# A change to a kernel

A Trainium2 kernel in raw Bass. Each change is traced through the code before it is run; then its result is given, and at the end why.

## The inputs

From the reference program:

~~~python
D_MODEL = 1024
BATCH = 1
SEQ = 512
DEPTH = 1
D_A = D_MODEL
CONV_A_WIDTH = 3
D_R = (D_MODEL * 5) // 4
N_RG_BLOCKS = 10
RG_BLOCK = D_R // N_RG_BLOCKS
CONV_R_WIDTH = 4
RG_C = 8.0
SPLITS = (D_A, 2 * D_A, 3 * D_A, 3 * D_A + D_R, 3 * D_A + 2 * D_R, 3 * D_A + 2 * D_R + D_MODEL)
D_IN = 3 * D_A + 2 * D_R + 2 * D_MODEL
N_EXPERTS = 16
N_GROUPS = 4
EXPERTS_PER_GROUP = N_EXPERTS // N_GROUPS
TOP_K = 2
D_FF_EXPERT = D_MODEL // 2
DN_ALPHA = (2.0 * DEPTH) ** 0.25
DN_BETA = (8.0 * DEPTH) ** -0.25
LN_EPS = 1e-5
kernel_name = 'hybrid_conv_rglru_grouped_moe_deepnorm'
_drawn_inputs = setup_inputs
def setup_inputs(seed: int = 0) -> dict:
    key = jax.random.key(seed)
    ks = jax.random.split(key, 24)
    def nrm(k, shape, scale):
        return jax.random.normal(k, shape, jnp.float32) * scale
    u = jax.random.uniform(ks[10], (DEPTH, D_R), jnp.float32, minval=0.9, maxval=0.999)
    p = u ** (1.0 / RG_C)
    rg_lambda = jnp.log(p) - jnp.log1p(-p)
    return {
        'x': nrm(ks[0], (BATCH, SEQ, D_MODEL), 1.0),
        'w_in': nrm(ks[1], (DEPTH, D_MODEL, D_IN), D_MODEL ** -0.5),
        'conv_a_w': nrm(ks[2], (DEPTH, CONV_A_WIDTH, D_A), CONV_A_WIDTH ** -0.5),
        'w_branch_a': nrm(ks[3], (DEPTH, D_A, D_MODEL), DN_BETA * D_A ** -0.5),
        'conv_r_w': nrm(ks[4], (DEPTH, CONV_R_WIDTH, D_R), CONV_R_WIDTH ** -0.5),
        'conv_r_b': nrm(ks[5], (DEPTH, D_R), 0.01),
        'w_rg_a': nrm(ks[6], (DEPTH, N_RG_BLOCKS, RG_BLOCK, RG_BLOCK), RG_BLOCK ** -0.5),
        'b_rg_a': nrm(ks[7], (DEPTH, N_RG_BLOCKS, RG_BLOCK), 0.01),
        'w_rg_x': nrm(ks[8], (DEPTH, N_RG_BLOCKS, RG_BLOCK, RG_BLOCK), RG_BLOCK ** -0.5),
        'b_rg_x': nrm(ks[9], (DEPTH, N_RG_BLOCKS, RG_BLOCK), 0.01),
        'rg_lambda': rg_lambda,
        'w_branch_r': nrm(ks[11], (DEPTH, D_R, D_MODEL), DN_BETA * D_R ** -0.5),
        'w_out': nrm(ks[12], (DEPTH, D_MODEL, D_MODEL), DN_BETA * D_MODEL ** -0.5),
        'ln1_g': 1.0 + nrm(ks[13], (DEPTH, D_MODEL), 0.02),
        'ln1_b': nrm(ks[14], (DEPTH, D_MODEL), 0.02),
        'w_router': nrm(ks[15], (D_MODEL, N_EXPERTS), D_MODEL ** -0.5),
        'b_router': nrm(ks[16], (N_EXPERTS,), 0.01),
        'w_exp_gate': nrm(ks[17], (DEPTH, N_EXPERTS, D_MODEL, D_FF_EXPERT), D_MODEL ** -0.5),
        'w_exp_up': nrm(ks[18], (DEPTH, N_EXPERTS, D_MODEL, D_FF_EXPERT), D_MODEL ** -0.5),
        'w_exp_down': nrm(ks[19], (DEPTH, N_EXPERTS, D_FF_EXPERT, D_MODEL), DN_BETA * D_FF_EXPERT ** -0.5),
        'ln2_g': 1.0 + nrm(ks[20], (DEPTH, D_MODEL), 0.02),
        'ln2_b': nrm(ks[21], (DEPTH, D_MODEL), 0.02),
    }
def setup_inputs(seed=0):
    import zlib
    import numpy as np
    out = dict(_drawn_inputs(seed))
    spreads = {}
    factors = {'b_rg_a': 84.043, 'b_rg_x': 32.393, 'ln2_g': 25.722, 'ln2_b': 23.947, 'conv_r_b': 2.717}
    for name, (base, spread) in spreads.items():
        noise = np.random.default_rng([zlib.crc32(name.encode()), seed]).standard_normal(out[name].shape)
        drawn = base * np.exp(spread * noise) if base else spread * noise
        out[name] = __import__('jax').numpy.asarray(drawn.astype(out[name].dtype))
    for name, factor in factors.items():
        out[name] = (out[name] * factor).astype(out[name].dtype)
    return out
~~~

## The kernel

This version passes the check below. Parts that the changes do not touch are left out, as marked.

~~~python
from contextlib import ExitStack
import concourse.bass as bass
from concourse import mybir
P = 128
F32 = mybir.dt.float32
F32R = mybir.dt.float32r
BF16 = mybir.dt.bfloat16
I32 = mybir.dt.int32
U32 = mybir.dt.uint32
ACT = mybir.ActivationFunctionType
ALU = mybir.AluOpType
AX = mybir.AxisListType.X
# ... lines 13 to 19 left out
        self.eng, self.sem, self.n = eng, sem, 0
    def link(self, ins):
        ins.then_inc(self.sem, 1)
        self.n = self.n + 1
        self.eng.wait_ge(self.sem, self.n)
# ... lines 25 to 30 left out
def trunk_moe(nc, x, w_in, conv_a_w, w_branch_a, conv_r_w, conv_r_b, w_rg_a, b_rg_a, w_rg_x, b_rg_x,
              rg_lambda, w_branch_r, w_out, ln1_g, ln1_b, w_router, b_router,
              w_exp_gate, w_exp_up, w_exp_down, ln2_g, ln2_b, out):
    _, S, D = x.shape
    DR = conv_r_b.shape[1]
    NE, DF = w_exp_gate.shape[1], w_exp_gate.shape[3]
    GRP = 4
    NG = NE // GRP
    KD, KR, KF = D // P, DR // P, DF // P
    TT = S // P
    ALPHA = 2.0 ** 0.25
    BLOCKS = NE + (2 * S - 1) // (P + 1)
    ROWS = 2 * S
# ... lines 44 to 59 left out
    out2 = out.rearrange("a s d -> (a s) d")
# ... lines 61 to 65 left out
    ys = nc.dram_tensor("ys", (ROWS + P, D), F32, kind="Internal").ap()
    tab = nc.dram_tensor("tab", (BLOCKS * P, 3), I32, kind="Internal").ap()
    with ExitStack() as ctx:
        base = (nc.sbuf_base + 31) // 32 * 32
        def at(name, kib, shape, dt=F32):
            return nc.alloc_sbuf_tensor_at(name, shape, dt, offset=base + int(kib * KIB))
        def sem(name):
            return ctx.enter_context(nc.semaphore(name))
# ... lines 74 to 100 left out
        x1 = at("x1", 186, [P, TT, D])
        ident = at("ident", 202, [P, P])
        before = at("before", 202.5, [P, P])
# ... lines 104 to 113 left out
        slots = at("slots", 206.25, [P, P], BF16)
        pick = at("pick", 206.5, [P, 2, TT, 3], I32)
        lists = at("lists", 206.625, [P, BLOCKS, 3], I32)
# ... lines 117 to 120 left out
        keys = at("keys", 205.3125, [P, 3, TT])
# ... lines 122 to 137 left out
        o_hi = [at(f"o_hi{h}", o, [P, KD, S], F32R) for h, o in enumerate([76, 106])]
        o_lo = [at(f"o_lo{h}", o, [P, KD, S], F32R) for h, o in enumerate([0, 122])]
        st1 = at("st1", 207, [P, TT, 20])
        est = [at(f"est{s}", o, [P, 4, DF]) for s, o in enumerate([16, 24, 32, 40, 106, 114])]
        ehi = [at(f"ehi{s}", o, [P, 4, DF], F32R) for s, o in enumerate([48, 64, 76, 0, 122, 170])]
        elo = [at(f"elo{s}", o, [P, 4, DF], F32R) for s, o in enumerate([56, 96, 84, 8, 130, 178])]
        xe = [at("xe0", 138, [P, D]), at("xe1", 92, [P, D])]
# ... lines 145 to 147 left out
        xe1_lo = at("xe1_lo", 166, [P, KD, P], F32R)
        sg = at("sg", 150, [P, DF])
        hb = at("hb", 152, [P, DF])
        hT_hi = at("hT_hi", 154, [P, KF, P], F32R)
        hT_lo = at("hT_lo", 156, [P, KF, P], F32R)
        yb = [at("yb0", 158, [P, D]), at("yb1", 72, [P, D])]
# ... lines 154 to 163 stand in the diff
        ps6 = [psC[0][:, 0, :], psC[0][:, 1, :], psC[1][:, 0, :], psC[1][:, 1, :], psB[0], psB[1]]
        logit_ps = [psB[0][:, t * NE:(t + 1) * NE] for t in range(TT - 1)] + [psB[1][:, 0:NE]]
        pick_ps = [None, psC[1][:, 0, :], psC[1][:, 1, :]]
        out_ps = [pairs[3], pairs[0], pairs[1], pairs[2]]
        x_landed = [sem(f"x_landed{t}") for t in range(TT)]
        sp_step = sem("sp_step")
# ... lines 170 to 250 left out
        e_landed = [sem(f"e_landed{s}") for s in range(6)]
        gu_hi = sem("gu_hi")
        gu_lo = sem("gu_lo")
        gu_used = sem("gu_used")
        d_hi = sem("d_hi")
        d_lo = sem("d_lo")
        d_used = sem("d_used")
# ... lines 258 to 267 left out
        h_t = sem("h_t")
        h_h = sem("h_h")
        h_l = sem("h_l")
        y_evac = sem("y_evac")
        y_stored = [sem(f"y_stored{p}") for p in range(2)]
        more_stored = sem("more_stored")
        ys_zeroed = sem("ys_zeroed")
# ... lines 275 to 280 stand in the diff
        out_ready = sem("out_ready")
        stored = sem("stored")
        C_CA = lambda k, j: k * KD + j
        C_CR = lambda k, j: 3 * KD + k * KR + j
        C_CB = 3 * KD + 4 * KR
        C_BA, C_BX, C_LAM = C_CB + KR, C_CB + 2 * KR, C_CB + 3 * KR
# ... lines 287 to 290 left out
        def load_expert(sp, b, s, expert=None, again=False):
            if again or b > 0:
                if s < 4:
                    sp.wait_ge(gu_lo, b * 4 + (s - 3))
                else:
                    sp.wait_ge(d_lo, b * 2 + (s - 5))
            if expert is not None:
                sp.wait_ge(gu_lo, 4 * NE)
# ... lines 299 to 308 left out
            sp.dma_start(est[s][:], src).then_inc(e_landed[s], 16)
        @block.sync
        def _(sp):
            def load_x(t):
                sp.dma_start(x1[:, t, :], x2[t * P:(t + 1) * P, :]).then_inc(x_landed[t], 16)
# ... lines 314 to 318 left out
            def part(view, c0, j):
# ... lines 320 to 382 left out
            for q, v in enumerate((ln1_g, ln1_b)):
                sp.dma_start(ln1_gb[q][:], v.to_broadcast([P, D])).then_inc(ln1_landed, 16)
# ... lines 385 to 389 left out
            for t in range(TT - 1):
                sp.wait_ge(x1_done, t + 1)
                sp.dma_start(x1d[t * P:(t + 1) * P, :], x1[:, t, :]).then_inc(x1_stored, 16)
# ... lines 393 to 398 left out
            sp.dma_start(x1d[S - P:S, :], x1[:, TT - 1, :]).then_inc(x1_stored, 16)
            for s in range(4):
                load_expert(sp, 2, s)
            for s in range(4, 6):
                load_expert(sp, 1, s)
            with sp.Fori(3, NE) as b:
                for s in range(4):
                    load_expert(sp, b, s, again=True)
                for s in (4, 5):
# ... lines 408 to 432 stand in the diff
            nc.gpsimd.memset(ones[:], 1.0).then_inc(pool_step, 1)
            nc.gpsimd.memset(zero[:], 0.0).then_inc(pool_step, 1)
            nc.gpsimd.iota(iota_e[:], pattern=[[1, NE]], base=0, channel_multiplier=0,
                           allow_small_or_imprecise_dtypes=True).then_inc(pool_step, 1)
            nc.gpsimd.iota(slots[:], pattern=[[1, P]], base=0, channel_multiplier=0,
                           allow_small_or_imprecise_dtypes=True).then_inc(pool_step, 1)
            pool.wait_ge(pool_step, 4)
            nc.gpsimd.affine_select(out=ident[:], in_=ones[:], compare_op=ALU.is_equal, fill=0.0,
# ... lines 441 to 454 left out
            for q, row in enumerate((S, ROWS)):
# ... lines 456 to 462 left out
            for n in range(2 * TT):
                pool.wait_ge(tile_done, 21 + n)
                pool.dma_start(ys[n * P:(n + 1) * P, :], zero[:]).then_inc(ys_zeroed, 16)
            pool.wait_ge(tab_cleared, 16)
            pool.wait_ge(trash_zeroed, 16)
            pool.wait_ge(ys_zeroed, 16 * 2 * TT)
            def gather(b, idx):
                pool.indirect_dma_start(out=xe[b % 2][:], out_offset=None, in_=x1d,
                                        in_offset=bass.IndirectOffsetOnAxis(ap=idx, axis=0),
                                        bounds_check=S - 1, oob_is_err=False).then_inc(xe_landed[b % 2], 16)
            def scatter(b, idx):
# ... lines 474 to 480 stand in the diff
                gather(e, pick0[:, e:e + 1])
            pool.wait_ge(dest_done, 1)
            for n in range(2):
                for t in range(TT):
                    pool.indirect_dma_start(
                        out=tab, out_offset=bass.IndirectOffsetOnAxis(ap=dest[:, n, t:t + 1], axis=0),
                        in_=pick[:, n, t, :], in_offset=None).then_inc(scat, 16)
            pool.wait_ge(scat, 16 * 2 * TT)
            pool.dma_start(lists[:], tab.rearrange("(b p) w -> p b w", p=P)).then_inc(lists_landed, 16)
            pool.wait_ge(lists_landed, 16)
            for b in range(3, NE):
                pool.wait_ge(xe_t, b - 1)
# ... lines 493 to 500 stand in the diff
                with pool.Fori(0, more) as i:
                    pool.wait_ge(more_stored, i * 16 + 16)
                    pool.wait_ge(xe_t, i + NE)
                    pool.dma_start(cur[:], tab[ds(i * P + NE * P, P), :]).then_inc(cur_landed, 16)
                    pool.wait_ge(cur_landed, i * 16 + 16)
                    pool.sem_inc(pool_step, 1)
                    pool.indirect_dma_start(out=xe[0][:], out_offset=None, in_=x1d,
                                            in_offset=bass.IndirectOffsetOnAxis(ap=cur[:, 0:1].bitcast(U32), axis=0)
                                            ).then_inc(more_landed, 16)
                    pool.wait_ge(y_evac, i * 2 + (2 * NE + 2))
                    pool.sem_inc(pool_step, 1)
# ... lines 512 to 520 stand in the diff
                pe.wait_ge(x_landed[t], 16)
                if t >= 2:
                    pe.wait_ge(xt_lo, t - 1)
                for k in range(KD):
                    mm = pe.transpose(psC[t % 2][:, k // 4, (k % 4) * P:(k % 4 + 1) * P],
                                      x1[:, t, k * P:(k + 1) * P], ident[:])
                mm.then_inc(xt_t, 1)
            def early_warm(n):
                for _ in range(n):
                    pe.matmul(psB[1][:, 0:P], ones[:], ones[:], start=True, stop=True)
            def first_half(ks):
                m_hi, m_lo = (buf[:, :, 0:SH] for buf in (xT_hi, xT_lo))
                for k in ks:
                    pe.matmul(psA[0][:, 0:SH], whi[0][:, k, :], m_hi[:, k, :], start=(k == 0), stop=False)
                    pe.matmul(psA[0][:, 0:SH], whi[0][:, k, :], m_lo[:, k, :], start=False, stop=False)
                    pe.matmul(psA[0][:, 0:SH], wlo[0][:, k, :], m_hi[:, k, :], start=False, stop=(k == KD - 1))
# ... lines 537 to 550 left out
            pe.transpose(psB[0][:, 0:NROW], rows[0:NROW, :], ident[0:NROW, 0:NROW]).then_inc(chan_t, 1)
            def product(bank, stat, moving, K, ready=None):
                (s_hi, s_lo), (m_hi, m_lo) = stat, moving
                for k in range(K):
# ... lines 555 to 558 left out
                    mm = pe.matmul(bank, s_lo[:, k, :], m_hi[:, k, :], start=False, stop=(k == K - 1))
# ... lines 560 to 567 left out
            def rg(j, p, first=False):
# ... lines 569 to 572 left out
                for n in range(2):
                    pe.matmul(psB[n], rg_hi[p][:, n, :], xc_hi[:], start=True, stop=False)
                    pe.matmul(psB[n], rg_hi[p][:, n, :], xc_lo[:], start=False, stop=False)
                    mm = pe.matmul(psB[n], rg_lo[p][:, n, :], xc_hi[:], start=False, stop=True)
                mm.then_inc(rg_done, 1)
# ... lines 578 to 625 left out
            def out_tile(h, t, between={}):
# ... lines 627 to 629 left out
                for k in range(KD):
# ... lines 631 to 639 left out
                    mm = pe.matmul(out_ps[t][:, h, :], mg_hi[:, k, cols], o_lo[h][:, k, :], start=False,
                                   stop=(k == KD - 1))
                mm.then_inc(o_done, 1)
            def r_back(t, h):
                pe.wait_ge(r_done, h * TT + t + 1)
                for k in range(4 * h, 4 * h + 4):
                    mm = pe.transpose(out_ps[t][:, h, (k % 4) * P:(k % 4 + 1) * P],
# ... lines 647 to 654 left out
            def router_part(t, ks):
                for k in ks:
                    mm = pe.matmul(logit_ps[t], x1T[:, t, k, :], wr[:, k, :],
# ... lines 658 to 691 left out
            for q in range(TT):
                mm = pe.matmul(psB[1][:, TT * NE:(TT + 1) * NE], ones_b[:], sel[:, q, :],
                               start=(q == 0), stop=(q == TT - 1))
            mm.then_inc(pos_done, 1)
            def rows_t(b, p, landed, count):
                pe.wait_ge(landed, count)
                if not (isinstance(b, int) and b == 0):
                    pe.wait_ge(xe_l, b)
                for k in range(KD):
                    mm = pe.transpose(psC[0][:, k // 4, (k % 4) * P:(k % 4 + 1) * P],
                                      xe[p][:].rearrange("p (c k) -> p k c", k=KD)[:, k, :], ident[:])
                mm.then_inc(xe_t, 1)
            def gate_up(b, first=False, parts=range(4), rows=None):
                x_hi, x_lo = rows or (xe_hi, xe_lo)
                if not first:
                    pe.wait_ge(xe_l, b + 1)
                for s in parts:
                    if first and s < 2:
                        pe.wait_ge((x0_l, xe_l)[s], 1)
                    if s % 2 == 0 and not first:
                        pe.wait_ge((silu_done, h_done)[s // 2], b)
                    pe.wait_ge(gu_lo, b * 4 + (s + 1))
                    for k in range(4):
                        q = 4 * (s % 2) + k
                        pe.matmul(psA[s // 2], x_hi[:, q, :], ehi[s][:, k, :], start=(q == 0), stop=False)
                        pe.matmul(psA[s // 2], x_hi[:, q, :], elo[s][:, k, :], start=False, stop=False)
                        mm = pe.matmul(psA[s // 2], x_lo[:, q, :], ehi[s][:, k, :], start=False,
                                       stop=(q == KD - 1))
                    mm.then_inc(gu_used, 1)
            def hidden_t(b, first=False):
                pe.wait_ge(h_done, b + 1)
                if not first:
                    pe.wait_ge(h_l, b)
                for k in range(KF):
# ... lines 726 to 736 stand in the diff
                        for n in range(2):
                            at_k = 2 * q + n
                            pe.matmul(psB[n], hT_hi[:, k, :], ehi[4 + s][:, at_k, :], start=(k == 0), stop=False)
                            pe.matmul(psB[n], hT_hi[:, k, :], elo[4 + s][:, at_k, :], start=False, stop=False)
                            mm = pe.matmul(psB[n], hT_lo[:, k, :], ehi[4 + s][:, at_k, :], start=False,
                                           stop=(k == KF - 1))
                    mm.then_inc(d_used, 1)
            def picks(e):
                for q in range(TT):
                    mm = pe.matmul(pick_ps[e][:, 0:2], chosen_by[:, e - 1, q, :], tokid[:, q, :],
                                   start=(q == 0), stop=(q == TT - 1))
                mm.then_inc(pick_t, 1)
            warm(6, psB[0])
            pe.wait_ge(x1_done, TT - 1)
            pe.wait_ge(x1_half, 1)
            for k in range(KD):
                if k == 4:
                    pe.wait_ge(x1_done, TT)
                for t in range(TT):
                    if k == 0:
                        pe.wait_ge(first_done, t + 1)
                    mm = pe.matmul(psC[0][:, k // 4, (k % 4) * P:(k % 4 + 1) * P], x1[:, t, k * P:(k + 1) * P],
                                   first_by[:, t, :], start=(t == 0), stop=(t == TT - 1))
                if k == 3:
                    mm.then_inc(x0_t, 1)
                    pe.wait_ge(by_done, 1)
                    picks(1)
            mm.then_inc(xe_t, 1)
            gate_up(0, first=True, parts=range(1))
            pe.wait_ge(by_done, 2)
            picks(2)
            gate_up(0, first=True, parts=range(1, 2))
            rows_t(1, 1, xe_landed[1], 16)
            gate_up(0, first=True, parts=range(2, 4))
            gate_up(1, parts=range(2), rows=(xe1_hi, xe1_lo))
            hidden_t(0, first=True)
            gate_up(1, parts=range(2, 4), rows=(xe1_hi, xe1_lo))
            rows_t(2, 0, xe_landed[0], 16)
            down(0, first=True)
            hidden_t(1)
            def turn(b, p, landed, count):
                gate_up(b)
                rows_t(b + 1, p, landed, count)
                down(b - 1)
                hidden_t(b)
            with pe.Fori(1, NE // 2 - 1) as i:
# ... lines 783 to 815 stand in the diff
                mm.then_inc(sum_done, 1)
        @block.scalar
        def _(act):
            A = nc.scalar.activation
            def hi(N, p, K=KD, first=False):
                n, half = N
                act.wait_ge(w_landed[p], half * 16 + 16)
                if not first:
                    act.wait_ge(tile_done, n - 1)
                A(whi[p][:, 0:K, :], wst[p][:, 0:K, :], ACT.Copy).then_inc(w_hi, 1)
            for t in range(TT):
                act.wait_ge(xt_t, t + 1)
                A(xT_hi[:, :, t * P:(t + 1) * P], psC[t % 2][:].rearrange("p a (b c) -> p (a b) c", c=P),
                  ACT.Copy).then_inc(xt_hi, 1)
# ... lines 830 to 833 left out
            A(decay[:, 1, :], chan[:, C_LAM:C_LAM + KR], ACT.Abs).then_inc(decay_act, 1)
            act.wait_ge(decay_act, 1)
            A(decay[:, 2, :], decay[:, 1, :], ACT.Exp, scale=-1.0).then_inc(decay_act, 1)
            def conv_start(j, p, first=False):
# ... lines 838 to 840 left out
                A(xc[p][:], psA[p], ACT.Identity, bias=_col(chan, C_CB, j),
                  scale=_col(chan, C_CR(3, 0), j)).then_inc(xc_start, 1)
            def rg_round(j, p, first=False):
                j, half = j
                act.wait_ge(rg_landed[p], half * 32 + 32)
                if not first:
                    act.wait_ge(rg_done, j - 1)
                A(rg_hi[p][:], rg_st[p][:], ACT.Copy).then_inc(rgw_hi, 1)
            def xc_round(j, p, first=False):
# ... lines 850 to 852 left out
                A(xc_hi[:], xc[p][:], ACT.Copy).then_inc(xc_h, 1)
            def sigmoids(j, p, first=False):
# ... lines 855 to 858 left out
                A(ig[p][:], psB[1], ACT.Sigmoid, bias=_col(chan, C_BX, j)).then_inc(gate_done, 1)
# ... lines 860 to 880 left out
            with act.Fori(0, KD // 2) as i:
                for q in range(2):
                    j, m = 2 * i + q, 3 * q
                    N = lambda n: (6 * i + (N_A + m + n), 3 * i + (N_A + m + n) // 2)
                    act.wait_ge(tile_done, 6 * i + (N_A + m + 1))
                    act.wait_ge(v_done, j)
                    A(tmp[0][:], ps6[m], ACT.Copy).then_inc(c_read, 1)
# ... lines 888 to 891 left out
                    A(tmp[2][:], tmp[1][:], ACT.Identity, bias=0.0, scale=_col(chan, C_CA(2, 0), j)).then_inc(t_start, 1)
                    if q == 0:
                        A(tf[:, ds(i * QC, QC)], zf[:, ds(i * QC, QC)], ACT.Tanh, scale=-0.5)
                        A(zf[:, ds(i * QC, QC)], zf[:, ds(i * QC, QC)], ACT.Exp).then_inc(a_done, 1)
                    hi(N(4), m % 2)
                    act.wait_ge(u_done, j + 1)
                    A(_tile(u_hi, j), tmp[3][:], ACT.Copy).then_inc(u_h, 1)
# ... lines 899 to 901 left out
            with act.Fori(0, KD // 2) as i:
                for p in range(2):
                    act.wait_ge(tile_done, 2 * i + (N_BA + p + 1))
                    A(_tile(ya, 2 * i + p), psA[p], ACT.Copy).then_inc(ya_done, 1)
                    hi((2 * i + (N_BA + p + 2), i + (N_BA + p + 2) // 2), p)
                    if p == 0:
                        act.wait_ge(a_done, i + 1)
                        A(tf[:, ds(i * QC, QC)], tf[:, ds(i * QC, QC)], ACT.Sqrt).then_inc(sq_done, 1)
            act.wait_ge(bt_done, 4)
            with act.Fori(0, KR // 2) as i:
                for p in range(2):
# ... lines 913 to 915 left out
                    A(yr[p][:], psB[p], ACT.Copy).then_inc(y_sq, 1)
                    hi((2 * i + (N_YR + p + 2), i + (N_YR + p + 2) // 2), p)
                    act.wait_ge(y_q, j + 1)
                    A(tmp[2][:], tmp[1][:], ACT.Sigmoid, scale=GELU_S * GELU_A).then_inc(y_sig, 1)
            def hg_round(j):
                act.wait_ge(hg_done, j + 1)
                A(_tile(hg_hi, j), _tile(ibuf, j), ACT.Copy).then_inc(hg_h, 1)
            act.wait_ge(hg_done, KR)
            with act.Fori(0, KD // 2) as i:
                for p in range(2):
                    act.wait_ge(tile_done, 2 * i + (N_GA + p + 1))
                    act.wait_ge(m_done, 2 * i + p)
                    A(tmp[6][:], psA[p], ACT.Sigmoid).then_inc(ga_read, 1)
# ... lines 929 to 947 left out
            for j in range(KD):
# ... lines 949 to 951 left out
                A(_tile(mg_hi, j), tmp[1][:], ACT.Copy).then_inc(mg_h, 1)
                if j in (3, 4, 5, 6):
                    o_round(j - 3)
            def e_round(b, s, first=False):
                act.wait_ge(e_landed[s], b * 16 + 16)
                if not first:
                    if s < 4:
                        act.wait_ge(gu_used, b * 4 + (s - 3))
                    else:
                        act.wait_ge(d_used, b * 2 + (s - 5))
                A(ehi[s][:], est[s][:], ACT.Copy).then_inc(gu_hi if s < 4 else d_hi, 1)
            act.wait_ge(mg_l, KD)
            def rT_copy(t, halves=(0, 1)):
                lo, n = 4 * halves[0], 4 * len(halves)
                A(x1T[:, t, lo:lo + n], out_ps[t][:, halves[0]:halves[-1] + 1, :].rearrange("p a (k c) -> p (a k) c", c=P),
                  ACT.Copy).then_inc(x1T_done, 1)
            def std(t):
                act.wait_ge(var_done, t + 1)
                A(st1[:, t, 15:16], st1[:, t, 14:15], ACT.Sqrt).then_inc(std_done, 1)
# ... lines 971 to 996 left out
            A(r16[1][:], r16[0][:], ACT.Exp).then_inc(exp_done, 1)
# ... lines 998 to 1000 left out
            def rows_round(b, first=False):
                act.wait_ge(xe_t, b + 1)
                if not first:
                    act.wait_ge(gu_used, b * 4)
                A(xe_hi[:], psC[0][:].rearrange("p a (k c) -> p (a k) c", c=P), ACT.Copy).then_inc(xe_h, 1)
# ... lines 1006 to 1008 left out
            def silu(b, first=False):
                act.wait_ge(gu_used, b * 4 + 2)
                if not first:
                    act.wait_ge(h_done, b)
                A(sg[:], psA[0], ACT.Silu).then_inc(silu_done, 1)
            def hidden_round(b, first=False):
                act.wait_ge(h_t, b + 1)
                if not first:
                    act.wait_ge(d_used, b * 2)
                A(hT_hi[:], psC[1][:, 0, :].rearrange("p (k c) -> p k c", c=P), ACT.Copy).then_inc(h_h, 1)
            def y_out(b, s):
                act.wait_ge(d_used, b * 2 + 2)
                if b < 2:
                    act.wait_ge(lists_landed, 16)
                else:
                    act.wait_ge(y_stored[b % 2], b // 2 * 16)
                A(yb[b % 2][:, s * DF:(s + 1) * DF], psB[s], ACT.Copy,
                  scale=lists[:, b, 2:3].bitcast(F32)).then_inc(y_evac, 1)
# ... lines 1027 to 1045 left out
            A(xe1_hi[:], psC[0][:].rearrange("p a (k c) -> p (a k) c", c=P), ACT.Copy).then_inc(xe_h, 1)
            silu(0, first=True)
            e_round(1, 2)
            e_round(1, 3)
            hidden_round(0, first=True)
            e_round(2, 0)
            e_round(2, 1)
            silu(1)
            act.wait_ge(xe_t, 3)
            A(xe_hi[:], psC[0][:].rearrange("p a (k c) -> p (a k) c", c=P), ACT.Copy).then_inc(xe_h, 1)
            e_round(2, 2)
            e_round(2, 3)
            e_round(1, 4)
            e_round(1, 5)
            hidden_round(1)
            for s in range(2):
                y_out(0, s)
# ... lines 1063 to 1080 stand in the diff
                        e_round(b, s)
                    rows_round(b)
                    silu(b)
                    for s in range(2):
                        e_round(b, 4 + s)
                    hidden_round(b)
                    act.wait_ge(d_used, b * 2 + 2)
                    act.wait_ge(more_stored, i * 16 + 16)
                    A(yb[0][:], pairs[3][:].rearrange("p a s -> p (a s)"), ACT.Copy,
                      scale=lists[:, ds(b, 1), 2].bitcast(F32)).then_inc(y_evac, 2)
# ... lines 1091 to 1093 left out
        def _(dve):
            V = nc.vector
            chain = Chain(dve, dve_step)
            def lo(N, p, K=KD):
                dve.wait_ge(w_hi, N + 1)
                V.tensor_tensor(wlo[p][:, 0:K, :], wst[p][:, 0:K, :], whi[p][:, 0:K, :],
                                ALU.subtract).then_inc(w_lo, 1)
            for t in range(TT):
                dve.wait_ge(xt_hi, t + 1)
                V.tensor_tensor(xT_lo[:, :, t * P:(t + 1) * P],
                                psC[t % 2][:].rearrange("p a (b c) -> p (a b) c", c=P),
                                xT_hi[:, :, t * P:(t + 1) * P], ALU.subtract).then_inc(xt_lo, 1)
# ... lines 1106 to 1108 left out
            V.tensor_copy(chan[:, 0:NROW], psB[0][:, 0:NROW]).then_inc(chan_ready, 1)
# ... lines 1110 to 1131 left out
            def rg_rest(j, p):
                dve.wait_ge(rgw_hi, j + 1)
                V.tensor_tensor(rg_lo[p][:], rg_st[p][:], rg_hi[p][:], ALU.subtract).then_inc(rgw_lo, 1)
            def conv_rest(j, p):
                dve.wait_ge(xc_start, j + 1)
                for k in (2, 1, 0):
                    d = 3 - k
                    ins = V.scalar_tensor_tensor(xc[p][:, d:S], psA[p][:, 0:S - d], _col(chan, C_CR(k, 0), j),
# ... lines 1140 to 1142 left out
                ins.then_inc(xc_done, 1)
            def xc_rest(j, p):
                dve.wait_ge(xc_h, j + 1)
                V.tensor_tensor(xc_lo[:], xc[p][:], xc_hi[:], ALU.subtract).then_inc(xc_l, 1)
# ... lines 1147 to 1176 left out
            def gated_conv(i):
                for q in range(2):
                    j, m = 2 * i + q, 3 * q
                    N = 6 * i + (N_A + m)
# ... lines 1181 to 1214 left out
            for n, v in enumerate((wr, wr_b)):
                ins = V.tensor_reduce(wr_sum[:, n, :], v[:].rearrange("p k e -> p e k"), AX, ALU.add)
# ... lines 1217 to 1271 left out
            def e_rest(b, s):
                if s < 4:
                    dve.wait_ge(gu_hi, b * 4 + (s + 1))
                else:
                    dve.wait_ge(d_hi, b * 2 + (s - 3))
                V.tensor_tensor(elo[s][:], est[s][:], ehi[s][:], ALU.subtract).then_inc(gu_lo if s < 4 else d_lo, 1)
# ... lines 1278 to 1311 left out
            def variance(u, n, count, eps=LN_EPS):
                dve.wait_ge(stats_done, count)
                for v in range(u, u + n):
                    ins = V.bn_aggr(stat[:, 24 + 2 * v:26 + 2 * v],
                                    stat[:, 12 * v:12 * v + 12].rearrange("p (a c) -> p a c", c=6))
                chain.link(ins)
                for v in range(u, u + n):
                    ins = V.tensor_scalar(stat[:, 28 + v:29 + v], stat[:, 25 + 2 * v:26 + 2 * v], eps, 0.25,
                                          ALU.add, ALU.mult)
                ins.then_inc(var_done, 1)
            def rstd(u, n, count):
                dve.wait_ge(std_done, count)
                chain.link(V.reciprocal(stat[:, 32 + u:32 + u + n], stat[:, 30 + u:30 + u + n]))
                for v in range(u, u + n):
                    ins = V.scalar_tensor_tensor(stat[:, 34 + v:35 + v], stat[:, 32 + v:33 + v],
# ... lines 1327 to 1330 left out
            def scale_rows(row, src, u, gb, done):
                chain.link(V.scalar_tensor_tensor(row, src, stat[:, 24 + 2 * u:25 + 2 * u], gb[:, 0, :],
                                                  ALU.subtract, ALU.mult))
                V.scalar_tensor_tensor(row, row, stat[:, 38 + u:39 + u], gb[:, 1, :],
                                       ALU.mult, ALU.add).then_inc(done, 1)
# ... lines 1336 to 1361 left out
            def beats(o, v):
                o = o[:].rearrange("p g (a b) -> p g a b", b=4)
                for d, mine, other in ((1, o[:, :, 0:3, 0], o[:, :, 0:3, 3]),
# ... lines 1365 to 1367 left out
                    ins = V.tensor_tensor(other, v[:, :, d:4], v[:, :, 0:4 - d], ALU.is_gt)
# ... lines 1369 to 1371 left out
            for t in range(TT):
                dve.wait_ge(logit_done, max(t + 1, TT - 1))
                ins = V.scalar_tensor_tensor(lb[:, t, :], logit_ps[t], st1[:, t, 18:19],
# ... lines 1375 to 1390 left out
            for e in range(3):
                ins = V.tensor_scalar(keys[:, e, :], sel[:, :, e], -1000.0, 1000.0, ALU.mult, ALU.add)
# ... lines 1393 to 1398 left out
            def listed(e):
                dve.wait_ge(key_done, e + 1)
                for t in range(TT):
                    ins = V.tensor_scalar(chosen_by[:, e - 1, t, :], slots[:], keys[:, e, t:t + 1], None, ALU.is_equal)
                ins.then_inc(by_done, 1)
            def picked(e):
                dve.wait_ge(pick_t, e)
                V.tensor_scalar(pick0[:, e:e + 1], pick_ps[e][:, 0:1], pick_ps[e][:, 1:2],
                                None, ALU.add).then_inc(pick_done, 1)
            for e in range(3):
                V.tensor_tensor(keys[:, e, :], keys[:, e, :], at_pos[:, :, e], ALU.add).then_inc(key_done, 1)
# ... lines 1410 to 1434 left out
            def rows_half(q):
                dve.wait_ge((x0_h, xe_h)[q], 1)
                V.tensor_tensor(xe_lo[:, 4 * q:4 * q + 4], psC[0][:, q, :].rearrange("p (k c) -> p k c", c=P),
                                xe_hi[:, 4 * q:4 * q + 4], ALU.subtract).then_inc((x0_l, xe_l)[q], 1)
# ... lines 1439 to 1449 left out
            for n in range(2):
                ins = V.scalar_tensor_tensor(pick[:, n, :, 2].bitcast(F32), r1[5 + n][:], 1.0 / ALPHA, r1[8][:],
                                             ALU.mult, ALU.mult)
            ins.then_inc(dest_done, 1)
# ... lines 1454 to 1456 left out
            def rows_rest(b):
                dve.wait_ge(xe_h, b + 1)
                V.tensor_tensor(xe_lo[:], psC[0][:].rearrange("p a (k c) -> p (a k) c", c=P), xe_hi[:],
                                ALU.subtract).then_inc(xe_l, 1)
            def hidden(b, first=False):
                dve.wait_ge(silu_done, b + 1)
                dve.wait_ge(gu_used, b * 4 + 4)
                if not first:
                    dve.wait_ge(h_t, b)
                V.tensor_tensor(hb[:], sg[:], psA[1], ALU.mult).then_inc(h_done, 1)
            def hidden_rest(b):
                dve.wait_ge(h_h, b + 1)
                V.tensor_tensor(hT_lo[:], psC[1][:, 0, :].rearrange("p (k c) -> p k c", c=P), hT_hi[:],
                                ALU.subtract).then_inc(h_l, 1)
# ... lines 1471 to 1482 left out
            V.tensor_tensor(xe1_lo[:], psC[0][:].rearrange("p a (k c) -> p (a k) c", c=P), xe1_hi[:],
                            ALU.subtract).then_inc(xe_l, 1)
# ... lines 1485 to 1490 left out
            chain.link(V.tensor_scalar(owner, owner, float(NE - 1), None, ALU.min))
# ... lines 1492 to 1494 left out
            e_rest(0, 4)
            e_rest(1, 2)
            e_rest(1, 3)
            hidden_rest(0)
            e_rest(0, 5)
            e_rest(2, 0)
            e_rest(2, 1)
            hidden(1)
            rows_rest(2)
            e_rest(2, 2)
            e_rest(2, 3)
            e_rest(1, 4)
            e_rest(1, 5)
            hidden_rest(1)
# ... lines 1509 to 1531 stand in the diff
                with dve.Fori(0, more) as i:
                    b = i + NE
                    for s in range(4):
                        e_rest(b, s)
                    rows_rest(b)
                    hidden(b)
# ... lines 1538 to 1543 stand in the diff
                moments([pairs[t][:, h, :] for h in range(2)], t % 2)
# ... lines 1545 to 1554 stand in the diff
    act.wait_ge(var_done, count + 1)
    act.activation(stat[:, 30 + u:30 + u + n], stat[:, 28 + u:28 + u + n], ACT.Sqrt).then_inc(std_done, 1)
def _tile(buf, j):
    if isinstance(j, int):
        return buf[:, j, :]
    return buf[:, ds(j, 1), :].rearrange("p a s -> p (a s)")
# ... lines 1561 to 1583 left out
~~~

## The check

Each version is built for the chip and then run in the instruction-level simulator with its race detector on. The run must end, and the outputs must be finite and agree with the reference within bounds. A version can fail by a data race, a semaphore race, a deadlock, NaN or inf, wrong values, a read of memory that it has not written, or a refusal by the build. The simulator fills memory that was never written with NaN and refuses most reads of bytes that still belong to an earlier tile. The race detector takes semaphore waits and drains, with what follows from them, as order. Queue order serves between TensorE's matmuls and transposes, except in the row-tile case below; on another engine it does not order a compute instruction's write after an earlier compute instruction's read, whatever the distance. It also counts as data races, when nothing orders them, two engines on one PSUM bank and 32-partition quadrant, reads included; two matmuls from different row tiles of one tiling mode into one bank and quadrant; and two Pool instructions in which different Q7 cores both read or both write the same 16 partitions, the cores being counted from each operand's start partition. A wait on an engine's compute instruction covers its earlier compute instructions. Most reads of SBUF or PSUM bytes last written under another tensor's name are refused, padding included.

## Change 1, to the kernel above

~~~diff
--- before.py
+++ after.py
@@ -154,10 +154,17 @@
         last_hi = at("last_hi", 72, [P, D], F32R)
         last_lo = at("last_lo", 92, [P, D], F32R)
         last_by = at("last_by", 104, [P, S], F32R)
-        ln2_gb = at("ln2_gb", 162, [P, 2, D])
+        ln2_gb = at("ln2_gb", 0, [P, 2, D])
+        dl_hi = [at(f"dl_hi{n}", 16 + 8 * n, [P, 4, DF], F32R) for n in range(2)]
+        dl_lo = [at(f"dl_lo{n}", 32 + 8 * n, [P, 4, DF], F32R) for n in range(2)]
+        h15_hi = at("h15_hi", 158, [P, KF, P], F32R)
+        h15_lo = at("h15_lo", 160, [P, KF, P], F32R)
+        prev_hi = at("prev_hi", 162, [P, D], F32R)
+        prev_lo = at("prev_lo", 166, [P, D], F32R)
+        prev_by = [at(f"prev_by{t}", o, [P, P], F32R) for t, o in enumerate([202.5, 203.5, 204, 205.5])]
         chosen_by = at("chosen_by", 152, [P, 2, TT, P], BF16)
         first_by = at("first_by", 150, [P, TT, P])
-        yg = at("yg", 0, [P, 2, TT, D])
+        yg = [[at(f"yg{n}{t}", o + 4 * n, [P, D]) for t, o in enumerate([48, 56, 64, 96])] for n in range(2)]
         pairs = [ctx.enter_context(nc.psum_tensor(f"ps{n}", [P, 2, S], F32)) for n in "CDAB"]
         psC = pairs[0:2]
         psA, psB = ([pair[:, i, :] for i in range(2)] for pair in pairs[2:4])
@@ -275,6 +282,9 @@
         last_l = sem("last_l")
         last_listed = sem("last_listed")
         pre_done = sem("pre_done")
+        pair_done = sem("pair_done")
+        got_again = sem("got_again")
+        again_done = sem("again_done")
         sum_done = sem("sum_done")
         ln2_landed = sem("ln2_landed")
         got = [sem(f"got{t}") for t in range(TT)]
@@ -408,25 +418,33 @@
                     load_expert(sp, b - 1, s, again=True)
             for s in (4, 5):
                 load_expert(sp, NE - 1, s)
+            def load_pair(t, landed):
+                for n in range(2):
+                    sp.dma_start(yg[n][t][:], ys[n * S + t * P:n * S + (t + 1) * P, :]).then_inc(landed, 16)
+            sp.wait_ge(y_stored[0], (NE // 2 - 1) * 16)
+            sp.wait_ge(y_stored[1], (NE // 2 - 2) * 16)
+            sp.wait_ge(more_stored, 16)
+            sp.wait_ge(gu_used, 4 * NE - 2)
+            for t in range(TT):
+                load_pair(t, got[t])
             sp.wait_ge(plan_done, 2)
             more = sp.value_load(plan[0:1, 7:8], min_val=0, max_val=BLOCKS - NE)
             with sp.If(more > 0):
+                sp.wait_ge(d_used, 2 * NE)
                 with sp.Fori(0, more) as i:
                     e = sp.value_load(plan[0:1, ds(i, 1)], min_val=0, max_val=NE - 1)
                     for s in range(6):
                         load_expert(sp, i + NE, s, expert=e, again=True)
+                sp.wait_ge(more_stored, more * 16 + 16)
+                for t in range(TT):
+                    load_pair(t, got_again)
+            sp.wait_ge(gu_used, 4 * NE)
+            sp.wait_ge(more_stored, more * 16 + 16)
             for n, v in enumerate((ln2_g, ln2_b)):
                 sp.dma_start(ln2_gb[:, n, :], v.to_broadcast([P, D])).then_inc(ln2_landed, 16)
-            for p in range(2):
-                sp.wait_ge(y_stored[p], (NE // 2 - 1) * 16)
-            sp.wait_ge(gu_used, 4 * NE)
-            sp.wait_ge(more_stored, more * 16 + 16)
-            for t in range(TT):
-                for n in range(2):
-                    sp.dma_start(yg[:, n, t, :], ys[n * S + t * P:n * S + (t + 1) * P, :]).then_inc(got[t], 16)
             for t in range(TT):
                 sp.wait_ge(out_ready, t + 1)
-                sp.dma_start(out2[t * P:(t + 1) * P, :], yg[:, 0, t, :]).then_inc(stored, 16)
+                sp.dma_start(out2[t * P:(t + 1) * P, :], yg[0][t][:]).then_inc(stored, 16)
             sp.wait_ge(stored, 16 * TT)
         @block.gpsimd
         def _(pool):
@@ -474,7 +492,7 @@
                 pool.wait_ge(y_evac, b * 2 + 2)
                 pool.indirect_dma_start(out=ys, out_offset=bass.IndirectOffsetOnAxis(ap=idx, axis=0),
                                         in_=yb[b % 2][:], in_offset=None, bounds_check=ROWS - 1,
-                                        oob_is_err=False).then_inc(y_stored[b % 2] if b < NE - 2 else more_stored, 16)
+                                        oob_is_err=False).then_inc(y_stored[b % 2] if b < NE - 3 else more_stored, 16)
             pool.wait_ge(x1_stored, 16 * TT)
             for e in (1, 2):
                 pool.wait_ge(pick_done, e)
@@ -493,8 +511,11 @@
                 gather(b, lists[:, b, 0:1].bitcast(U32))
                 if b >= 4:
                     scatter(b - 4, lists[:, b - 4, 1:2].bitcast(U32))
-            for b in range(NE - 4, NE - 1):
+            for b in range(NE - 4, NE - 2):
                 scatter(b, lists[:, b, 1:2].bitcast(U32))
+            for t in range(TT):
+                pool.wait_ge(got[t], 32)
+                nc.gpsimd.tensor_tensor(yg[0][t][:], yg[0][t][:], x1[:, t, :], ALU.add).then_inc(pre_done, 1)
             pool.wait_ge(plan_done, 2)
             more = pool.value_load(plan[0:1, 7:8], min_val=0, max_val=BLOCKS - NE)
             with pool.If(more > 0):
@@ -512,9 +533,6 @@
                     pool.indirect_dma_start(out=ys, out_offset=bass.IndirectOffsetOnAxis(ap=cur[:, 1:2].bitcast(U32),
                                                                                          axis=0),
                                             in_=yb[0][:], in_offset=None).then_inc(more_stored, 16)
-            for t in range(TT):
-                pool.wait_ge(got[t], 32)
-                nc.gpsimd.tensor_tensor(yg[:, 0, t, :], yg[:, 0, t, :], x1[:, t, :], ALU.add).then_inc(pre_done, 1)
         @block.tensor
         def _(pe):
             def x_back(t):
@@ -726,11 +744,11 @@
                     mm = pe.transpose(psC[1][:, 0, k * P:(k + 1) * P],
                                   hb[:].rearrange("p (c k) -> p k c", k=KF)[:, k, :], ident[:])
                 mm.then_inc(h_t, 1)
-            def down(b, first=False):
+            def down(b, first=False, parts=range(2)):
                 pe.wait_ge(h_l, b + 1)
                 if not first:
                     pe.wait_ge(y_evac, b * 2)
-                for s in range(2):
+                for s in parts:
                     pe.wait_ge(d_lo, b * 2 + (s + 1))
                     for q in range(2):
                         k = 2 * s + q
@@ -783,33 +801,51 @@
                 turn(2 * i, 1, xe_landed[1], i * 16 + 16)
                 turn(2 * i + 1, 0, xe_landed[0], i * 16 + 16)
             turn(NE - 2, 1, xe_landed[1], NE // 2 * 16)
-            gate_up(NE - 1, parts=range(2))
-            down(NE - 2)
-            gate_up(NE - 1, parts=range(2, 4))
+            def last_down():
+                pe.wait_ge(h_l, NE)
+                for s in range(2):
+                    pe.wait_ge(d_lo, NE * 2 - 1 + s)
+                    for q in range(2):
+                        k = 2 * s + q
+                        for n in range(2):
+                            at_k = 2 * q + n
+                            pe.matmul(psA[n], h15_hi[:, k, :], dl_hi[s][:, at_k, :], start=(k == 0), stop=False)
+                            pe.matmul(psA[n], h15_hi[:, k, :], dl_lo[s][:, at_k, :], start=False, stop=False)
+                            mm = pe.matmul(psA[n], h15_lo[:, k, :], dl_hi[s][:, at_k, :], start=False,
+                                           stop=(k == KF - 1))
+                    mm.then_inc(d_used, 1)
+            gate_up(NE - 1)
+            down(NE - 2, parts=range(1))
             hidden_t(NE - 1)
-            down(NE - 1)
+            down(NE - 2, parts=range(1, 2))
+            last_down()
             pe.wait_ge(plan_done, 2)
             more = pe.value_load(plan[0:1, 7:8], min_val=0, max_val=BLOCKS - NE)
             with pe.If(more > 0):
-                pe.wait_ge(last_l, 2)
+                pe.wait_ge(last_l, 4)
                 with pe.Fori(0, more) as i:
                     rows_t(i + NE, 0, more_landed, i * 16 + 16)
                     gate_up(i + NE)
                     hidden_t(i + NE)
                     down(i + NE)
+                pe.wait_ge(y_evac, (more + NE) * 2)
+                pe.wait_ge(again_done, 2 * TT)
             for t in range(TT):
-                pe.wait_ge(pre_done, t + 1)
-                if t == TT - 1:
-                    pe.wait_ge(y_evac, (more + NE) * 2)
+                pe.wait_ge(pair_done, t + 1)
+                if t == 2:
+                    pe.wait_ge(y_evac, NE * 2)
+                    pe.wait_ge(last_l, 4)
+                for h in range(2):
+                    pe.matmul(pairs[t][:, h, :], ident[:], yg[0][t][:, h * S:(h + 1) * S], start=True, stop=False)
+                if t == 0:
+                    pe.wait_ge(last_listed, 2)
                     pe.wait_ge(last_l, 2)
                 for h in range(2):
-                    for n in range(2):
-                        pe.matmul(pairs[t][:, h, :], ident[:], yg[:, n, t, h * S:(h + 1) * S],
-                                  start=(n == 0), stop=False)
-                if t == 0:
-                    pe.wait_ge(last_listed, 1)
-                    pe.wait_ge(last_l, 2)
+                    for part in (prev_hi, prev_lo):
+                        pe.matmul(pairs[t][:, h, :], prev_by[t][:], part[:, h * S:(h + 1) * S], start=False, stop=False)
                 for h in range(2):
+                    if t == 0:
+                        pe.wait_ge(last_l, 3 + h)
                     for part in (last_hi, last_lo):
                         mm = pe.matmul(pairs[t][:, h, :], last_by[:, t * P:(t + 1) * P], part[:, h * S:(h + 1) * S],
                                        start=False, stop=(part is last_lo))
@@ -1063,18 +1099,24 @@
             for b in range(2, NE - 1):
                 turn(b)
             silu(NE - 1)
+            act.wait_ge(gu_lo, 4 * NE)
+            for n in range(2):
+                act.wait_ge(e_landed[4 + n], NE * 16)
+                A(dl_hi[n][:], est[4 + n][:], ACT.Copy).then_inc(d_hi, 1)
+            act.wait_ge(h_t, NE)
+            act.wait_ge(y_stored[0], (NE // 2 - 1) * 16)
+            A(h15_hi[:], psC[1][:, 0, :].rearrange("p (k c) -> p k c", c=P), ACT.Copy).then_inc(h_h, 1)
             for s in range(2):
-                y_out(NE - 2, s)
-            e_round(NE - 1, 4)
-            e_round(NE - 1, 5)
-            hidden_round(NE - 1)
-            act.wait_ge(y_stored[1], (NE // 2 - 1) * 16)
+                act.wait_ge(d_used, (NE - 1) * 2)
+                A(prev_hi[:, s * DF:(s + 1) * DF], psB[s], ACT.Copy, scale=lists[:, NE - 2, 2:3].bitcast(F32)).then_inc(y_evac, 1)
+            act.wait_ge(more_stored, 16)
             for s in range(2):
                 act.wait_ge(d_used, NE * 2)
-                A(last_hi[:, s * DF:(s + 1) * DF], psB[s], ACT.Copy, scale=lists[:, NE - 1, 2:3].bitcast(F32)).then_inc(y_evac, 1)
+                A(last_hi[:, s * DF:(s + 1) * DF], psA[s], ACT.Copy, scale=lists[:, NE - 1, 2:3].bitcast(F32)).then_inc(y_evac, 1)
             act.wait_ge(plan_done, 2)
             more = act.value_load(plan[0:1, 7:8], min_val=0, max_val=BLOCKS - NE)
             with act.If(more > 0):
+                act.wait_ge(pair_done, TT)
                 with act.Fori(0, more) as i:
                     b = i + NE
                     for s in range(4):
@@ -1509,23 +1551,40 @@
             with dve.Fori(2, NE - 1) as b:
                 turn(b)
             dve.wait_ge(lists_landed, 16)
-            token, tail = keys[:, 0, :], keys[:, 1, :]
-            chain.link(V.tensor_copy(token[:, 0:1], lists[:, NE - 1, 0:1]))
-            for t in range(TT):
-                ins = V.tensor_scalar(tail[:, t:t + 1], token[:, 0:1], -float(t * P), None, ALU.add)
-            chain.link(ins)
-            for t in range(TT):
-                ins = V.tensor_scalar(last_by[:, t * P:(t + 1) * P], slots[:], tail[:, t:t + 1], None, ALU.is_equal)
-            ins.then_inc(last_listed, 1)
-            e_rest(NE - 1, 4)
+            def placed(e, token, tail, out):
+                chain.link(V.tensor_copy(token, lists[:, e, 0:1]))
+                for t in range(TT):
+                    ins = V.tensor_scalar(tail[:, t:t + 1], token, -float(t * P), None, ALU.add)
+                chain.link(ins)
+                for t in range(TT):
+                    ins = V.tensor_scalar(out(t), slots[:], tail[:, t:t + 1], None, ALU.is_equal)
+                ins.then_inc(last_listed, 1)
+            def last_weights(n):
+                dve.wait_ge(d_hi, NE * 2 - 1 + n)
+                V.tensor_tensor(dl_lo[n][:], est[4 + n][:], dl_hi[n][:], ALU.subtract).then_inc(d_lo, 1)
+            def remainder(ps, e, y_hi, y_lo, s, count):
+                dve.wait_ge(y_evac, count)
+                half = slice(s * DF, (s + 1) * DF)
+                V.scalar_tensor_tensor(y_lo[:, half], ps[s], lists[:, e, 2:3].bitcast(F32),
+                                       y_hi[:, half], ALU.mult, ALU.subtract).then_inc(last_l, 1)
+            def pair(t):
+                dve.wait_ge(pre_done, t + 1)
+                V.tensor_tensor(yg[0][t][:], yg[0][t][:], yg[1][t][:], ALU.add).then_inc(pair_done, 1)
+            placed(NE - 1, keys[:, 0, 0:1], keys[:, 1, :], lambda t: last_by[:, t * P:(t + 1) * P])
+            last_weights(0)
             hidden(NE - 1)
-            hidden_rest(NE - 1)
-            e_rest(NE - 1, 5)
+            last_weights(1)
+            dve.wait_ge(h_h, NE)
+            V.tensor_tensor(h15_lo[:], psC[1][:, 0, :].rearrange("p (k c) -> p k c", c=P), h15_hi[:],
+                            ALU.subtract).then_inc(h_l, 1)
+            placed(NE - 2, keys[:, 0, 1:2], keys[:, 2, :], lambda t: prev_by[t][:])
+            pair(0)
             for s in range(2):
-                dve.wait_ge(y_evac, NE * 2 - 1 + s)
-                half = slice(s * DF, (s + 1) * DF)
-                V.scalar_tensor_tensor(last_lo[:, half], psB[s], lists[:, NE - 1, 2:3].bitcast(F32),
-                                       last_hi[:, half], ALU.mult, ALU.subtract).then_inc(last_l, 1)
+                remainder(psB, NE - 2, prev_hi, prev_lo, s, NE * 2 - 3 + s)
+            for t in range(1, TT):
+                pair(t)
+            for s in range(2):
+                remainder(psA, NE - 1, last_hi, last_lo, s, NE * 2 - 1 + s)
             dve.wait_ge(plan_done, 2)
             more = dve.value_load(plan[0:1, 7:8], min_val=0, max_val=BLOCKS - NE)
             with dve.If(more > 0):
@@ -1538,6 +1597,11 @@
                     e_rest(b, 4)
                     e_rest(b, 5)
                     hidden_rest(b)
+                dve.wait_ge(got_again, 2 * TT * 16)
+                for t in range(TT):
+                    V.tensor_tensor(yg[0][t][:], yg[0][t][:], yg[1][t][:], ALU.add).then_inc(again_done, 1)
+                    dve.wait_ge(again_done, 2 * t + 1)
+                    V.tensor_tensor(yg[0][t][:], yg[0][t][:], x1[:, t, :], ALU.add).then_inc(again_done, 1)
             dve.wait_ge(ln2_landed, 32)
             def summed(t):
                 dve.wait_ge(sum_done, t + 1)
@@ -1545,10 +1609,12 @@
                 variance(t % 2, 1, 2 * TT + 2 * t + 2, LN_EPS / ALPHA ** 2)
             summed(0)
             for t in range(TT):
-                if t + 1 < TT:
+                if 0 < t < TT - 1:
                     summed(t + 1)
                 rstd(t % 2, 1, TT + 1 + t)
-                scale_rows(yg[:, 0, t, :], pairs[t][:].rearrange("p a s -> p (a s)"), t % 2, ln2_gb, out_ready)
+                scale_rows(yg[0][t][:], pairs[t][:].rearrange("p a s -> p (a s)"), t % 2, ln2_gb, out_ready)
+                if t == 0:
+                    summed(1)
 def _halves(row, S):
     return [row[:, h * S:(h + 1) * S] for h in range(2)]
 def _std(act, count, var_done, std_done, stat, u, n):
~~~

### Trace

1. Diff by hunk.
- Allocations: `ln2_gb` moves to 0-8 KiB; `dl_hi` 16-32, `dl_lo` 32-48, `h15_hi` 158-160, `h15_lo` 160-162, `prev_hi` 162-166, `prev_lo` 166-170, `prev_by` four half-KiB pieces; `yg` becomes eight 4 KiB tensors in 48-72 and 96-104.
- Semaphores: `pair_done`, `got_again`, `again_done`.
- SP: `ys` loads move before the `If`, are repeated inside it, and ln2 loads come later.
- Pool: block 13 signals `more_stored`; block 14 is no longer scattered; the x1 adds precede the `If`.
- PE: `down` takes parts, `last_down` writes psA, and final sums add `prev_*`.
- ACT and DVE: matching evacuation, weight split, `placed`, `remainder`, `pair`, a repeat of the pair sums, and a new LN order.

2. Scatter counts. With NE=16, `b < NE - 3` sends b=0,2..12 (seven) to `y_stored[0]`, total 112, and b=1,3..11 (six) to `y_stored[1]`, total 96. b=13 gives `more_stored` 16. SP waits exactly 112, 96 and 16, which are full totals, so no partial DMA count satisfies them. ACT's `y_out(13)` asks `y_stored[1]` for 6*16=96, which is available. Could a later block's increment meet the wait for 16? The extra scatters come after Pool's `pool.wait_ge(got[t], 32)`, which follows SP's wait, and after ACT's later `y_evac`. Unambiguous.

3. `yg` bytes. 48-56 is `ehi0`, 56-64 `elo0`, 64-72 `ehi1`, 96-104 `elo1`. Their last readers are gate_up(15) parts 0 and 1, whose increments bring `gu_used` to 61 and 62. SP waits for `4 * NE - 2` = 62. The DVE reads of `ehi` precede `gu_lo`, which PE awaited. Ordered.

4. `dl_hi` lies over est0 and est1. ACT waits `gu_lo, 4 * NE`, so DVE finished reading all four buffers; ACT's own reads came before those and are covered by the wait. `dl_lo` lies over est2 and est3 and is written after `d_hi` 31, then 32, which ACT issues after `gu_lo` 64. So the write after DVE's own reads is ordered by semaphores. Counts: blocks 0-14 give `d_hi` 30, then 31 and 32. `NE * 2 - 1 + n` gives 31, 32, and PE's `d_lo` waits match. est4 and est5 need `e_landed` 256, the sixteenth load; those loads wait `d_lo` 29 and 30, from block 14.

5. `h15_hi` and `h15_lo` share yb0. Is scatter(12) finished reading? ACT waits `y_stored[0]` for 112 before writing, and DVE writes `h15_lo` after `h_h` 16. Both are closed. down(14) keeps reading `hT_hi` and ehi4/ehi5, which no block 15 instruction now overwrites.

6. Could the new PE order deadlock? gate_up(15) runs whole, then down(14) part 0, hidden_t(15), part 1, last_down. A steady turn likewise completes gate_up(b+1) before down(b). ACT after turn 14: silu(15) needs `gu_used` 62; the dl copies need loads and `gu_lo`; then `h_t` 16. PE reaches that transpose with `y_evac` 28 (`y_out(13)`), `d_lo` 29 and `h_done` 16. DVE gets `d_hi` 31 before hidden(15), and `d_hi` 32 before `h_h`. Nothing among these waits for last_down. The bodies of ACT and DVE `turn` are left out; the removed tail shows that they stop short of block 15's s=4 and 5.

7. PSUM. last_down writes psA with `h_l` 16, which follows hidden(15) and silu(15), the last psA readers. Part 1 of down(14) writes psB; `y_evac` 28 clears it. ACT reads psB halves at `d_used` 30 into `prev_hi`, making `y_evac` 29 and 30. DVE `remainder(psB...)` waits for 29 and 30, one bank behind ACT. The psA pair uses 31 and 32. While ACT reads psA, DVE may read psB: different banks.

8. Final sums. t=0 writes psC[0], whose reader `rows_rest(15)` is covered by `xe_l` 16. t=1 writes psC[1]; `h_l` 16 covers both ACT and DVE readers. t=2 waits `y_evac` 32 and `last_l` 4 before psA, and that also covers psB for t=3. `prev_*` needs `last_l` 2, and each last half needs 3+h. `last_listed` 2 covers both selections. Each bank begins with start=True on ident, adds two prev and two last products, and stops on `last_lo`. As the PSUM page states, the first matmul clears its bank's bits; no other group opens in that bank. Each h has its own.

9. Values. ys holds blocks 0-13 over zeroed rows; blocks 14 and 15 enter by one-hot products, with scale `lists[:, e, 2:3]` each. `placed` uses separate tokens `keys[:,0,0:1]` and `0,1:2`, and tails keys 1 and 2. Each read after write there has `chain.link`. The slots reach 127, exact in bf16. x1 is added once by Pool, then yg1 by DVE after `pre_done`, then PE reads after `pair_done`. No term is doubled.

10. `prev_hi` and `prev_lo`, 162-170: `xe1_lo` was there, read in gate_up(1), long finished through `gu_used`. `last_hi` over yb1 waits `more_stored` 16. `prev_by[0]` lies over `before`. What stood at 203.5, 204 and 205.5 is in left-out lines; the printed `keys` ends at about 205.36 and `slots` starts at 206.25, so neither is hit. No new piece extends past 206.

11. Path with more > 0. ACT waits `pair_done` 4 before overwriting `ehi0`; SP waits `d_used` 32 before est0 over `dl_hi`; PE waits `last_l` 4 before gate_up(16) on psA. Reloads follow `more_stored` at its full total, after the last down, so `ehi` is idle. DVE waits 128 of `got_again`, then writes sum and x1 with `again_done` between them, and PE asks for 8. Pool's extra scatters into ys come after its `got` waits, so the first ys reads have finished. The extra waits still match: `xe_t` 16, `y_evac` 34, `d_lo` 31 and 32 for est4 and est5.

12. `ln2_gb` is over `ehi3`: SP waits `gu_used` 64 and the `more_stored` total. DVE reads it after `ln2_landed` 32.

13. LN order: summed(0), finish 0, summed(1), summed(2), finish 1, summed(3), finish 2, finish 3. Each is summed once, in rising order, so `var_done` and `stats_done` counts hold. Slot 0 statistics are reused by summed(2), after row 0's reads, with chain waits of summed(1) between. `scale_rows` overwrites `yg[0][t]` only after `sum_done` t+1, when PE's reads are over. Operands are legal: Pool touches SBUF only, and each `remainder` has one PSUM tensor.

14. Weighing: no fault was found. The riskiest new access is the early DMA of `yg` over the gate weights, closed by `sp.wait_ge(gu_used, 4 * NE - 2)`. The residual doubt is the unseen tenants under `prev_by`. The forecast is a pass.

Verdict before the run: it passes the check (chance of passing: 80 in 100).

### Result

The version passed the check. It also gave the right result on a Trainium2 chip.

## Why change 1 passed

A near version deadlocked:

~~~text
DeadlockException: Deadlock detected!
simulate(): machine quiescent with 21 timeline(s) still parked — deadlock:
  core 0 I-4567: parked on SemWait { wait: SyncWait { sync_type: semaphore, id: 163, ant_name: Some("var_done"), wait_mode: sem_ge_imm, wait_value: Some(5), wait_reg: None }, receive_overhead_ns: 8 }
  core 0 I-5652: parked on SemWait { wait: SyncWait { sync_type: semaphore, id: 190, ant_name: Some("dve_step"), wait_mode: sem_ge_imm, wait_value: Some(177), wait_reg: None }, receive_overhead_ns: 7 }
[cut]
~~~

From that version to this one:

~~~diff
--- before.py
+++ after.py
@@ -830,5 +830,5 @@
                     down(i + NE)
                 pe.wait_ge(y_evac, (more + NE) * 2)
-                pe.wait_ge(again_done, TT)
+                pe.wait_ge(again_done, 2 * TT)
             for t in range(TT):
                 pe.wait_ge(pair_done, t + 1)
@@ -1600,5 +1600,6 @@
                 dve.wait_ge(got_again, 2 * TT * 16)
                 for t in range(TT):
-                    chain.link(V.tensor_tensor(yg[0][t][:], yg[0][t][:], yg[1][t][:], ALU.add))
+                    V.tensor_tensor(yg[0][t][:], yg[0][t][:], yg[1][t][:], ALU.add).then_inc(again_done, 1)
+                    dve.wait_ge(again_done, 2 * t + 1)
                     V.tensor_tensor(yg[0][t][:], yg[0][t][:], x1[:, t, :], ALU.add).then_inc(again_done, 1)
             dve.wait_ge(ln2_landed, 32)
~~~

The easiest place to break was the DVE repeat of the pair sums inside `dve.If(more > 0)`. `link` executes `self.n = self.n + 1` once, while the program is built, and bakes that count into `wait_ge`. The near version used `chain.link` there, so building it added TT = 4 to `n`, while the four `dve_step` increments happen only if the branch runs. When `more` is 0 they are skipped, and every later chain wait asks for 4 too many.

The message fits: one timeline is parked on `dve_step` at 177. The first later link is likely the trouble, at or before `bn_aggr` in `variance` under `summed(0)`. That instruction must finish before `var_done` rises from TT = 4 to 5, and another timeline is parked on `var_done` at 5, the count ACT needs for the fifth square root. The branch not being taken is inferred from this.

The passing version counts both adds on `again_done`, whose only waits, `2 * t + 1` on DVE and `2 * TT` on PE, stand inside the same conditional path. With `more` at 0 neither increments nor waits run, and the chain count stays true. With `more` above 0 the waits are 1, 3, 5, 7 and then 8, which the eight increments supply; that path was likely not run. The rule comes from the code of `link`; the message confirms it.

The trace in hindsight. The forecast was right. Step 11 came nearest, with "`again_done` between them, and PE asks for 8"; its count is correct, but it never asked why a chain link could not stand inside the `If`, and step 13 relied on "chain waits" without checking the build-time count across the branch. Step 10 is false in "`prev_hi` and `prev_lo`, 162-170: `xe1_lo` was there": `xe1_lo` covers 166-170 only, and the printed lines name no earlier tenant of 162-166 except the old `ln2_gb`. Step 10 also left the tenants under three `prev_by` pieces open, and step 6 leaned on the unprinted ACT and DVE `turn` bodies; the pass settles both for this run.

To carry over. When a change adds work inside a runtime `If`, check whether any helper used there advances a build-time semaphore count that waits after the branch depend on; use a semaphore whose waits stay in the same conditional path.
